# A change to a kernel

A Trainium2 kernel in raw Bass. Each change is traced through the code before it is run; then its result is given, and at the end why.

## The inputs

From the reference program:

~~~python
D_MODEL = 1024
BATCH = 1
SEQ = 256
DEPTH = 1
POOL_WINDOWS = (2, 4, 8, 16)
N_POOL_GROUPS = len(POOL_WINDOWS)
POOL_GROUP_DIM = D_MODEL // 8
POOL_WIDTH = N_POOL_GROUPS * POOL_GROUP_DIM
SSD_WIDTH = D_MODEL
SSD_HEAD_DIM = 64
SSD_HEADS = SSD_WIDTH // SSD_HEAD_DIM
SSD_GROUPS = 2
HEADS_PER_GROUP = SSD_HEADS // SSD_GROUPS
SSD_STATE = 128
SSD_CONV = 4
SSD_CHUNK = 128
CONV_DIM = SSD_WIDTH + 2 * SSD_GROUPS * SSD_STATE
MIX_WIDTH = POOL_WIDTH + SSD_WIDTH
IN_PROJ_DIM = POOL_WIDTH + SSD_WIDTH + CONV_DIM + SSD_HEADS
PEER_HEADS = 8
PEER_TOPK = 16
N_KEYS = 128
N_EXPERTS = N_KEYS * N_KEYS
D_KEY = 256
PEER_BLOCK = 128
N_MOD = 6
EPS = 1e-6
CHUNK = 64
LRU_WIDTH = D_MODEL
LRU_HEADS = 8
LRU_HEAD_DIM = LRU_WIDTH // LRU_HEADS
LRU_CONV = 4
LRU_C = 8.0
CONV_WIDTH = D_MODEL
CONV_GROUPS = 8
CONV_K = 3
N_BRANCHES = 2
IN_COLS = 2 * LRU_WIDTH + 3 * CONV_WIDTH + N_BRANCHES * D_MODEL
PEER_NKEYS = 128
PEER_N = PEER_NKEYS * PEER_NKEYS
PEER_DKEY = 256
def setup_inputs(seed=0):
    out = dict(first_inputs(seed))
    for name, value in second_inputs(seed + 1).items():
        if name != "x":
            out[name + "_2"] = value
    return out
def setup_inputs(seed=0):
    import zlib
    import numpy as np
    out = dict(_drawn_inputs(seed))
    spreads = {}
    factors = {'norm_mix': 2.856,
     'norm_ffn': 3.074,
     'pool_b': 3.633,
     'conv_b': 3.037,
     'ssd_norm': 3.465,
     'conv_a_b_2': 2.71,
     'b_a_2': 41.267,
     'b_x_2': 28.609,
     'final_g_2': 23.828,
     'd_skip': 19.202}
    for name, (base, spread) in spreads.items():
        noise = np.random.default_rng([zlib.crc32(name.encode()), seed]).standard_normal(out[name].shape)
        drawn = base * np.exp(spread * noise) if base else spread * noise
        out[name] = __import__('jax').numpy.asarray(drawn.astype(out[name].dtype))
    for name, factor in factors.items():
        out[name] = (out[name] * factor).astype(out[name].dtype)
    return out
~~~

## The kernel

This version passes the check below. Parts that the changes do not touch are left out, as marked.

~~~python
import numpy as np
import concourse.bass as bass
from concourse import mybir
from contextlib import ExitStack
P = 128
D = 1024
KC = D // P
T = 256
TT = T // P
POOL_W = (2, 4, 8, 16)
NPOOL = len(POOL_W)
SSD_TILES = 8
XBC_TILES = 12
HEADS = 16
# ... lines 15 to 20 left out
PH = 8
LISTS = 2 * PH
TOPK = 16
NKEYS = 128
# ... lines 25 to 27 left out
RING = 3
BLK = KC * P
# ... lines 30 to 41 left out
CIDENT, CONES, CMASK, CIOTA = 0, P, 2 * P, 3 * P
NCONST = 4 * P
def decoder_kernel(nc, A, out):
# ... lines 45 to 54 left out
    with ctx:
# ... lines 56 to 58 left out
        def S(name):
            if name not in sems:
                sems[name] = ctx.enter_context(nc.semaphore(name))
            return sems[name]
# ... lines 63 to 66 left out
        HC = KC // 2
        def normed(eng, tag, halves=2):
            eng.wait_ge(S("norm_done"), 2 * NORMED.index(tag) + halves)
        def split_ready(eng, tag, halves=2):
            eng.wait_ge(S("h_split"), 2 * SPLITS.index(tag) + halves)
# ... lines 72 to 76 left out
        ring = sb("ring", [P, RING, BLK])
# ... lines 78 to 96 left out
        ps_all = ctx.enter_context(nc.psum_tensor("ps", [P, 8, 512], fp32))
        PS = [ps_all[:, i, :] for i in range(8)]
        def xs_hi(c, n=1):
            return (w_hi, w_lo)[c // HC][:, :, :].rearrange("p a b -> p (a b)")[:, c % HC * T:(c % HC + n) * T]
        ident = cst[:, CIDENT:CIDENT + P]
        ones = cst[:, CONES:CONES + P]
# ... lines 103 to 107 left out
        def region(at, *shape):
            n = int(np.prod(shape))
            v = arena[:, at:at + n]
            if len(shape) == 2:
                return v.rearrange("p (a b) -> p a b", b=shape[1])
            if len(shape) == 3:
                return v.rearrange("p (a b c) -> p a b c", b=shape[1], c=shape[2])
            return v
        ADA_DVE = (0, 2, 3, 4, 5)
# ... lines 117 to 122 left out
        ada_acc = region(16384, 2, D)
# ... lines 124 to 131 left out
        w_dt = region(32612, KC, HEADS)
# ... lines 133 to 138 left out
        tok = region(12144, 5, HEADS)
# ... lines 140 to 143 left out
        pool_w = region(6656, NPOOL * P)
        pooled = region(9552, TT, NPOOL * P)
        band_a = region(10576, NPOOL, T)
        band_b = region(11600, NPOOL, P)
# ... lines 148 to 153 stand in the diff
        vv = region(20480, TT, LISTS, TOPK)
        ii = region(20992, TT, LISTS, TOPK).bitcast(u32)
        iif = region(21504, TT, LISTS, TOPK // 2).bitcast(fp16)
        tv = region(22016, TT, PH, TOPK)
# ... lines 158 to 178 left out
        xc = region(2080, KC, T)
# ... lines 180 to 182 left out
        ig = region(10272, KC, T)
# ... lines 184 to 192 left out
        wg2 = region(18496, 2, BLK)
        rows2 = region(31200, 2, T)
        ROW_BANKS = (0, 1, 6, 7)
        blocks = []
        def add(label, src, width=BLK, split=None):
            blocks.append((label, src, width, split))
        first = {}
        def mark(label):
            first[label] = len(blocks)
# ... lines 202 to 206 left out
        mark("w_in")
        for j in [*range(12, 24), *range(0, 12)]:
            add("w_in", A["w_in"][j], split="dve")
        def w_in_block(i):
            return first["w_in"] + i
        mark("w_out")
# ... lines 213 to 215 left out
        for kind, i in W_OUT:
            add("w_out", A[f"w_out_{kind}"][i])
        def w_out_block(kind, i):
            return first["w_out"] + W_OUT.index((kind, i))
        PAIRS = NKEYS // 2
        NBACK = PAIRS - 2
        def peer_blocks(l):
# ... lines 223 to 231 stand in the diff
        peer_blocks(0)
        mark("w_in2")
        SECT = 7
        NIN2 = SECT * KC
        GATE0 = 13
        EXP0 = GATE0 + KC - 1
        TANH0 = EXP0 + HC
        ROOT0 = TANH0 + HC + 1
        for s in range(NIN2):
            add("w_in2", A["w_in2"][s], split="dve")
        mark("w_out2")
        for m in range(KC):
            add("w_out2", A["w_out2"][m], split="dve")
        peer_blocks(1)
        def down_block_no(l, p):
            return first[f"exp{l}"] + 2 * p
# ... lines 248 to 264 left out
        def slot(n):
            return n % RING
        def x_tok(tt):
            return ring[:, slot(up_block_no(1, PAIRS) - 3 + tt), :]
# ... lines 269 to 273 left out
        def wait_parts(eng, n, at=None):
            eng.wait_ge(S(f"low{part_slot(n)}"), more_low(at) + (split_no[n] // RING + 1))
        def wait_slot(eng, n):
            m = n - RING
            if m >= 0:
                if blocks[m][3]:
                    wait_parts(eng, m)
                else:
                    eng.wait_ge(S("block_used"), m + 1)
        def make_high(act, m, at=None):
            act.wait_ge(S(f"block_in{slot(m)}"), more_in(at) + 16 * (m // RING + 1))
            if at:
                act.wait_ge(S("block_used"), more(at) + (m - RING + 1))
            elif last_split(m) is not None:
                act.wait_ge(S("block_used"), last_split(m) + 1)
            nc.scalar.activation(ring_hi[:, part_slot(m), :], ring[:, slot(m), :],
                                 ACT.Copy).then_inc(S("high"), 1)
        def make_low(eng, ns, n, at=None):
            eng.wait_ge(S("high"), more(at) + (split_no[n] + 1))
            ns.tensor_tensor(ring_lo[:, part_slot(n), :], ring[:, slot(n), :],
                             ring_hi[:, part_slot(n), :].bitcast(fp32), ALU.subtract)\
                .then_inc(S(f"low{part_slot(n)}"), 1)
        def full(eng, n):
            eng.wait_ge(S(f"block_in{slot(n)}"), 16 * (n // RING + 1))
        block = ctx.enter_context(nc.Block())
        @block.sync
        def _(sp):
# ... lines 301 to 304 left out
            def ada_direct_load(k):
                sp.dma_start(ada_direct[:, 2 * k:2 * k + 2, :].rearrange("p c n -> p (c n)"),
                             A["w_ada1"][:, 2 * k * D:2 * (k + 1) * D]).then_inc(S(f"ada_in1_{k}"), 16)
            def load(n, src, width):
                wait_slot(sp, n)
                sp.dma_start(ring[:, slot(n), 0:width], src).then_inc(S(f"block_in{slot(n)}"), 16)
            def experts(l):
                def table_load(name, i2, m, at=None):
# ... lines 313 to 318 left out
                    sp.dma_start(ring[:, slot(m), :], src).then_inc(S(f"block_in{slot(m)}"), 16)
# ... lines 320 to 339 left out
                if l == 1:
                    sp.dma_start(final_row, A["final_row"]).then_inc(S("x_back"), 16)
# ... lines 342 to 358 left out
                if l == 0:
                    sp.wait_ge(S("wf_ready0"), PAIRS)
                    sp.dma_start(xT[:, :, :], A["x_spill"]).then_inc(S("x_back"), 16)
                    return
                for tt in range(TT):
                    wait_parts(sp, up_block_no(1, PAIRS) - 3 + tt)
                    sp.dma_start(x_tok(tt), A["x_spill"].rearrange("p c t -> p (c t)")[:, tt * D:(tt + 1) * D])\
                        .then_inc(S("x_back"), 16)
            sp.dma_start(prm[:, :], A["prm"]).then_inc(S("prm_in"), 16)
            sp.dma_start(cst[:, :], A["cst"]).then_inc(S("cst_in"), 16)
            sp.dma_start(xT[:, :, :], A["xT"]).then_inc(S("x_in"), 16)
# ... lines 370 to 375 left out
            sp.dma_start(w_dt.rearrange("p c h -> p (c h)"), A["w_dt"]).then_inc(S("w_dt_in"), 16)
            load(2, *blocks[2][1:3])
            n = RING
            while n < len(blocks):
# ... lines 380 to 384 left out
                else:
                    load(n, src, width)
                    i = n - first["w_in"] - RING
                    if i == 11:
                        sp.wait_ge(S("ada_ps"), 1)
                        sp.wait_ge(S("ada_acc"), 1)
                        sp.dma_start(pool_w, A["pool_w"]).then_inc(S("pool_in"), 16)
                        sp.dma_start(region(10576, NPOOL * (T + P)), A["band"]).then_inc(S("pool_in"), 16)
                    if i == 20:
                        sp.wait_ge(S("conv_ready"), 1)
                        sp.wait_ge(S("dt_ps"), 1)
                        for k in range(4):
                            ada_load(2, k)
# ... lines 398 to 406 stand in the diff
                                     x_turned.rearrange("p a d -> p (a d)")).then_inc(S("x_out1"), 16)
                    b = n - first["w_out"]
                    if label == "w_out" and b == 2:
                        sp.wait_ge(S("ada_acc"), 2)
# ... lines 411 to 418 left out
                    if first["wq0"] < n <= first["wq0"] + 4:
                        if n == first["wq0"] + 1:
                            sp.wait_ge(S("w_out_evac"), KC)
                            sp.wait_ge(S("ada_acc"), 3)
                        ada_load(5, n - first["wq0"] - 1)
# ... lines 424 to 431 left out
        def _(pe):
            mm = nc.tensor.matmul
            def norm_sum(tag, bank=4):
                for c in range(KC):
                    if c % HC == 0:
                        pe.wait_ge(S("sq_ready"), 2 * HALVED.index(tag) + c // HC + 1)
                    last = mm(PS[bank][:, 0:T], ones, sq[:, c, :], start=(c == 0), stop=(c == KC - 1))
                last.then_inc(S("sumsq"), 1)
            def ada(s):
                i = ADA_DVE.index(s)
                pe.wait_ge(S("ada_acc"), i + 1)
                if i >= 2:
                    pe.wait_ge(S("mod_ready"), i + 1)
                for j in range(KC):
                    last = mm(PS[ADA_BANK[s]][:, j * ADA_COLS:(j + 1) * ADA_COLS],
                              ada_acc[:, i % 2, j * P:(j + 1) * P], ones[:, 0:ADA_COLS], start=True, stop=True)
                last.then_inc(S("ada_ps"), 1)
            def product(psum, stat, move, start, stop):
                (s_hi, s_lo), (m_hi, m_lo) = stat, move
                mm(psum, s_lo, m_hi, start=start, stop=False)
                mm(psum, s_hi, m_lo, start=False, stop=False)
# ... lines 453 to 460 stand in the diff
                    if chunk_sem:
                        pe.wait_ge(S(chunk_sem), chunk_base + c + 1)
                    move = (xs_hi(c), xs_lo[:, c, :]) if scaled else (h_hi[:, c, :], h_lo[:, c, :])
                    last = product(psum, parts(n, c * P, (c + 1) * P), move, c == 0, c == KC - 1)
                    if half_done and c == HC - 1:
                        last.then_inc(S(half_done), 1)
                last.then_inc(S("block_used"), 1)
            def split_pair(n, banks, chunk_sem, chunk_base=0):
                for k in range(2):
                    wait_parts(pe, n + k)
                for c in range(KC):
                    pe.wait_ge(S(chunk_sem), chunk_base + c + 1)
                    for k in range(2):
                        last = product(PS[banks[k]][:, 0:T], parts(n + k, c * P, (c + 1) * P),
                                       (h_hi[:, c, :], h_lo[:, c, :]), c == 0, c == KC - 1)
                        if c == KC - 1:
                            last.then_inc(S("block_used"), 1)
            def linear(n, psum, src):
                full(pe, n)
                for c in range(KC):
                    last = mm(psum, ring[:, slot(n), c * P:(c + 1) * P], src[:, c, :],
                              start=(c == 0), stop=(c == KC - 1))
                last.then_inc(S("block_used"), 1)
            def keep_warm(bank, count):
                for _ in range(count):
                    mm(PS[bank][:, 0:P], ident, ones, start=True, stop=True)
# ... lines 487 to 489 left out
            for j in range(KC):
                if j % 2 == 0:
                    pe.wait_ge(S(f"ada_in1_{j // 2}"), 16)
                for c in range(KC):
                    last = mm(PS[5 + j // 4][:, j % 4 * P:(j % 4 + 1) * P], ada_direct[:, j, c * P:(c + 1) * P],
# ... lines 495 to 499 left out
            def in_product(i):
                if i >= 3:
                    pe.wait_ge(S("w_in_evac"), i - 2)
                split_linear(w_in_block(i), PS[i % 3][:, 0:T])
            split_pair(w_in_block(0), (0, 1), "part_split")
            pe.wait_ge(S("w_dt_in"), 16)
            for c in range(KC):
                last = mm(PS[5][0:HEADS, 0:T], w_dt[:, c, :], hT[:, c, :], start=(c == 0), stop=(c == KC - 1))
# ... lines 508 to 513 left out
            for tt in range(TT):
                for g in range(NPOOL):
                    last = mm(PS[3 + tt][:, g * P:(g + 1) * P], u[:, g, tt * P:(tt + 1) * P],
# ... lines 517 to 522 left out
            for i, (row, c) in enumerate([(2, 0), (2, 1), (4, 0), (4, 1), (5, 0)]):
                last = nc.tensor.transpose(PS[7][:, P + i * HEADS:P + (i + 1) * HEADS],
# ... lines 525 to 553 left out
            def head_rows(h):
                if h >= len(ROW_BANKS):
                    pe.wait_ge(S("dec_ready"), h - len(ROW_BANKS) + 1)
                bank = PS[ROW_BANKS[h % 4]]
# ... lines 558 to 561 left out
                mm(bank[:, T:T + CH], pick_head, dts[:, 4, CH:], start=True, stop=True).then_inc(S("rows_ps"), 1)
# ... lines 563 to 567 left out
            def pool_rows(m):
# ... lines 569 to 580 left out
                if m % 2 == 1:
                    last.then_inc(S("block_used"), 1)
            pe.wait_ge(S("st_ready"), 1)
            for h in range(HEADS):
# ... lines 585 to 591 left out
                mm(dst[:, 0:CH], xdt[:, 0, pair], mdec[:, h % 2, 0:CH], start=True, stop=True)
                mm(dst[:, CH:2 * CH], xdt[:, 1, pair], mdec[:, h % 2, CH:2 * CH], start=True, stop=False)
                mm(dst[:, CH:2 * CH], stT[:, pair], cexp[:, h % 2, :],
                   start=False, stop=True).then_inc(S("y_ps"), 1)
                if h + 4 < HEADS:
                    head_rows(h + 4)
                if h == 3:
                    for g in range(NPOOL):
                        dst = PS[4 + g // 2][:, (g % 2) * T:(g % 2 + 1) * T]
                        mm(dst, pooled[:, 0, g * P:(g + 1) * P], band_a[:, g, :], start=True, stop=False)
                        last = mm(dst[:, P:], pooled[:, 1, g * P:(g + 1) * P], band_b[:, g, :], start=False, stop=True)
# ... lines 603 to 605 left out
                if h == HEADS - 2:
# ... lines 607 to 609 left out
            for c in range(KC):
                pe.wait_ge(S("chunk_sq"), c + 1)
                last = mm(PS[6][:, 0:T], ones, sq[:, c, :], start=(c == 0), stop=(c == KC - 1))
# ... lines 613 to 615 left out
                if c == 0:
                    pe.wait_ge(S("y_evac"), HEADS // 2 - 1)
                    full(pe, w_out_block("ssd", 0))
                last = mm(PS[SSD_BANK[0]][:, 0:T], ring[:, slot(w_out_block("ssd", 0)), c * P:(c + 1) * P], zs[:, c, :],
                          start=(c == 0), stop=(c == KC - 1))
            last.then_inc(S("block_used"), 1)
            def x_square_sum(c):
                pe.wait_ge(S("chunk_sq"), KC + c + 1)
                if c == 0:
                    pe.wait_ge(S("rms"), NORMS.index("ssd") + 1)
                last = mm(PS[6][:, 0:T], ones, sq[:, c, :], start=(c == 0), stop=(c == KC - 1))
                if c == KC - 1:
                    last.then_inc(S("sumsq"), 1)
            for m in range(1, KC):
                if m == 1:
                    pe.wait_ge(S("y_evac"), HEADS // 2)
# ... lines 632 to 644 left out
            def row_of(bank, col, tt, q):
                return mm(PS[bank][:, col:col + P], roots[:, tt, q:q + 1].to_broadcast([P, P]), ident,
                          start=True, stop=True)
            def square_sum(c, tt, rhs, bank):
                return mm(PS[bank][:, 0:rhs.shape[-1]], sq2[:, c, tt * P:(tt + 1) * P], rhs,
                          start=(c == 0), stop=(c == KC - 1))
            def peer(l):
                if l == 0:
                    split_pair(first["wq0"], (0, 1), "part_split", KC)
                for j in range(2 - 2 * l, LISTS):
# ... lines 655 to 661 stand in the diff
                    if l == 1 and j == 0:
                        pe.wait_ge(S("squares"), 2 + KC)
                        for tt in range(TT):
                            last = square_sum(KC - 1, tt, ones[:, 0:1], 4 + tt)
# ... lines 666 to 671 left out
                    if l == 1 and j == 8:
                        pe.wait_ge(S("rows_ready"), 2)
                        for tt in range(TT):
                            for f in range(2):
                                for k in range(4):
                                    last = nc.tensor.transpose(PS[4 + 2 * tt + f][:, k * P:(k + 1) * P],
                                                               xT[:, f * 4 + k, tt * P:(tt + 1) * P], ident)
                                last.then_inc(S("x_turn_ps"), 1)
                if l == 1:
                    split_ready(pe, "ffn1")
                    pe.wait_ge(S("x_turned"), 2 * TT)
                if l == 0:
# ... lines 684 to 702 stand in the diff
                    for k in range(2):
                        for i in range(turns[k]):
                            gates(GPP * (p - TOP) + k * turns[0] + i, 2 * GPP * 3 * at[0] if at else 0)
                        down_block(down_block_no(l, p), p, k, at)
                def gates(g, extra=0):
# ... lines 708 to 711 left out
                    for k in range(4):
                        for part in range(2):
                            last = mm(PS[half][:, k * P:(k + 1) * P],
# ... lines 715 to 727 left out
                for tt in range(TT):
                    pe.wait_ge(S(f"pick_ready{l}"), tt + 1)
                    for k in range(3):
                        last = nc.tensor.transpose(PS[2 + tt][:, k * P:(k + 1) * P], pick[:, tt, k, :], ident)
# ... lines 732 to 740 left out
                def up(m, p, at=None, start=False, stop=False):
                    pe.wait_ge(S(f"w_ready{l}"), more_pairs(at) + (p + 1))
                    for k in range(2):
# ... lines 744 to 753 left out
                        last.then_inc(S("block_used"), 1)
# ... lines 755 to 764 left out
                for tt in range(TT):
                    for q in range(2):
                        pe.wait_ge(S(f"ytok_ready{l}"), 2 * tt + q + 1)
                        for k in range(4):
                            last = nc.tensor.transpose(PS[4 + tt * 2 + q][:, k * P:(k + 1) * P],
                                                       ytok[:, tt, (q * 4 + k) * P:(q * 4 + k + 1) * P], ident)
                        last.then_inc(S(f"yT_ps{l}"), 1)
            peer(0)
            keep_warm(3, 15)
            for s in range(NIN2):
                if s >= KC + 4:
                    pe.wait_ge(S("in2_evac"), s - KC - 3)
                elif s >= 4:
                    pe.wait_ge(S("xa_evac"), s - 3)
# ... lines 779 to 785 stand in the diff
                        for c in range(KC):
                            last = square_sum(c, tt, sums_of[:, c, :], 4 + tt)
                    last.then_inc(S("ms_ps"), 1)
                if s == 2:
                    pe.wait_ge(S("root_ready"), 1)
# ... lines 791 to 794 left out
                if GATE0 <= s < GATE0 + KC:
                    j = s - GATE0
# ... lines 797 to 800 left out
                    if j >= 4:
                        pe.wait_ge(S("gate_evac"), j - 3)
                    for k in range(2):
                        a = (j % 4 * 2 + k) * P
                        last = mm(PS[4 + j % 4][:, k * T:(k + 1) * T], wg2[:, j // 4, a:a + P], xc[:, j, :],
                                  start=True, stop=True)
                    last.then_inc(S("gate_ps"), 1)
            for m in range(KC):
# ... lines 809 to 812 left out
                split_linear(first["w_out2"] + m, PS[m % 4][:, 0:T], chunk_sem="merged_split" if m == 0 else None)
                if m >= 1:
                    pe.wait_ge(S("squares"), 2 + m)
                    for tt in range(TT):
                        square_sum(m - 1, tt, ones[:, 0:1], 4 + tt)
            peer(1)
        @block.scalar
        def _(act):
            A_ = nc.scalar.activation
            def norm_act(tag, src, sem, vals, bank=4, first_blocks=None):
                for f in range(2):
                    act.wait_ge(S(sem), vals[f])
                    A_(sq[:, f * HC:(f + 1) * HC, :], src[:, f * HC:(f + 1) * HC, :], ACT.Square)\
                        .then_inc(S("sq_ready"), 1)
                if first_blocks is not None:
                    for k in range(RING):
                        make_high(act, first_blocks + k)
                act.wait_ge(S("sumsq"), NORMS.index(tag) + 1)
                A_(rstd, PS[bank][:, 0:T], ACT.Sqrt, bias=epsc[:, 0:1], scale=1.0 / D).then_inc(S("rms"), 1)
            def split_h(tag, src):
                for f in range(2):
                    normed(act, tag, f + 1)
                    A_(h_hi[:, f * HC:(f + 1) * HC, :], src[:, f * HC:(f + 1) * HC, :], ACT.Copy)\
                        .then_inc(S("h_high"), 1)
            def highs(n, count, evac):
                for j in range(count):
                    if j + RING < count:
                        make_high(act, n + j + RING)
# ... lines 841 to 846 left out
            for i in range(RING):
                make_high(act, w_in_block(i))
# ... lines 849 to 853 left out
            def evac_in(i):
                act.wait_ge(S("block_used"), w_in_block(i) + 1)
# ... lines 856 to 864 left out
                if i == 1:
                    act.wait_ge(S("dt_ps"), 1)
                    A_(dts[0:HEADS, 0, :], PS[5][0:HEADS, 0:T], ACT.Identity,
                       bias=prm[0:HEADS, COL["dt_bias"][0]:COL["dt_bias"][0] + 1]).then_inc(S("dt_evac"), 1)
                    act.wait_ge(S("dt_evac"), 1)
                    A_(dts[0:HEADS, 1, :], dts[0:HEADS, 0, :], ACT.Abs).then_inc(S("abs_done"), 1)
                    A_(lru_s[:, 1, :], col("lam", 0, 8), ACT.Abs).then_inc(S("abs_done"), 1)
                    act.wait_ge(S("abs_done"), 1)
                    A_(dts[0:HEADS, 1, :], dts[0:HEADS, 1, :], ACT.Exp, scale=-1.0).then_inc(S("exp_done"), 1)
# ... lines 874 to 877 left out
                if i == 4:
                    act.wait_ge(S("one_plus"), 1)
                    A_(dts[0:HEADS, 3, :], dts[0:HEADS, 2, :], ACT.Ln).then_inc(S("ln_done"), 1)
# ... lines 881 to 885 left out
                if i == 11:
                    act.wait_ge(S("acs_ready"), 1)
                    A_(dts[0:HEADS, 5, 0:CH], dts[0:HEADS, 4, 0:CH], ACT.Exp, scale=-1.0,
                       bias=dts[0:HEADS, 4, CH - 1:CH]).then_inc(S("dte_ready"), 1)
# ... lines 890 to 914 left out
            for h in range(HEADS):
# ... lines 916 to 929 left out
            act.wait_ge(S("sumsq"), NORMS.index("ssd") + 1)
            A_(rstd, PS[6][:, 0:T], ACT.Sqrt, bias=epsc[:, 0:1], scale=1.0 / D).then_inc(S("rms"), 1)
            def peer(l, x_sem):
                gelu = ACT.Gelu if l == 0 else ACT.Gelu_apprx_tanh
                if l == 0:
                    for m in range(KC):
                        if m == KC - 1:
                            make_high(act, first["wq0"])
                        act.wait_ge(S("w_out_evac"), m + 1)
                        A_(sq[:, m, :], xT[:, m, :], ACT.Square).then_inc(S("chunk_sq"), 1)
                    make_high(act, first["wq0"] + 1)
                    act.wait_ge(S("sumsq"), NORMS.index("ffn0") + 1)
                    A_(rstd, PS[6][:, 0:T], ACT.Sqrt, bias=epsc[:, 0:1], scale=1.0 / D).then_inc(S("rms"), 1)
                    act.wait_ge(S("mod_ready"), 5)
                    for c in range(KC):
# ... lines 945 to 947 left out
                        if c == 4:
                            make_high(act, first["wq0"] + 2)
                def evac_q(j):
                    if l == 0:
                        act.wait_ge(S("block_used"), first["wq0"] + j + 1)
# ... lines 953 to 960 left out
                        split_h("ffn1", hT[:, :, :])
                    elif 9 <= j < 9 + 2 * TT:
                        tt, f = (j - 9) // 2, (j - 9) % 2
                        act.wait_ge(S("x_turn_ps"), j - 8)
# ... lines 965 to 973 stand in the diff
                            last = A_(sc[:, tt, i:i + 4, :],
# ... lines 975 to 981 stand in the diff
                        for i in range(turns[k]):
                            gates(GPP * (p - TOP) + k * turns[0] + i, 2 * GPP * 3 * at[0] if at else 0)
                        make_high(act, m + RING + k, at)
                    act.wait_ge(S("block_used"), more(at) + (m + 2))
# ... lines 986 to 991 left out
                    dst = A[f"z{l}"][ds(more_pairs(at) + p, 1), :, :].rearrange("a p n -> (a p) n") if at \
                        else A[f"z{l}"][p]
# ... lines 994 to 1017 left out
                def weights_high(p, at=None, used=None):
                    act.wait_ge(S(f"wf_ready{l}"), more_pairs(at) + (p + 1))
                    if used is not None:
                        act.wait_ge(S("block_used"), more(at) + used)
                    A_(w_hi[:, p % 2, :], wf[:, p % 2, :], ACT.Copy).then_inc(S(f"w_high{l}"), 1)
                def up_pair(j, at=None):
                    m = up_block_no(l, j)
                    weights_high(j + 1, at, used=m)
                    make_high(act, m + RING, at)
                    if j < PAIRS - 2:
                        make_high(act, m + RING + 1, at)
# ... lines 1029 to 1039 left out
                if l == 0:
                    make_high(act, first["w_in2"])
# ... lines 1042 to 1052 left out
                for tt in range(TT):
                    for f in range(2):
                        if (tt, f) != (TT - 1, 1):
                            act.wait_ge(S("y_bank"), 2 * tt + f + 1)
                        else:
                            act.wait_ge(S("block_used"), up_block_no(l, PAIRS))
# ... lines 1059 to 1063 left out
            for c in range(KC):
                if c % HC == 0:
                    act.wait_ge(S("x_peer0"), c // HC + 1)
# ... lines 1067 to 1079 left out
            for s in range(2, NIN2):
# ... lines 1081 to 1083 left out
                else:
                    act.wait_ge(S("h_half"), 1)
                    act.wait_ge(S("merged"), HC)
                    A_(h_hi[:, 0:HC, :], gg[:, 0:HC, :], ACT.Copy).then_inc(S("merged_high"), HC)
                if s == 5:
                    split_h("mix2", hT[:, :, :])
                if sec > 0:
                    act.wait_ge(S("block_used"), w_in2_block(s) + 1)
# ... lines 1092 to 1096 left out
                if GATE0 <= s < GATE0 + KC:
# ... lines 1098 to 1100 left out
                    A_(ig[:, k, :], PS[4 + k % 4][:, T:2 * T], ACT.Sigmoid, bias=col("b_x", k))\
                        .then_inc(S("gate_evac"), 1)
                if EXP0 <= s < EXP0 + HC:
                    i = s - EXP0
                    if i == 0:
                        act.wait_ge(S("lam_ready"), 1)
                        act.wait_ge(S("gate_evac"), KC)
# ... lines 1108 to 1111 left out
                if TANH0 <= s < TANH0 + HC:
# ... lines 1113 to 1115 left out
                    if i % 2 == 1:
                        last.then_inc(S("th_ready"), 1)
# ... lines 1118 to 1122 left out
            A_(h_hi[:, HC:KC - 1, :], gg[:, HC:KC - 1, :], ACT.Copy).then_inc(S("merged_high"), KC - 1 - HC)
# ... lines 1124 to 1136 left out
        def _(dve):
            v = nc.vector
            counts = {}
            def link(ins, signal="dve_chain", by=1):
                counts[signal] = counts.get(signal, 0) + by
                ins.then_inc(S(signal), by)
                dve.wait_ge(S(signal), counts[signal])
            TTn, TS, STT = v.tensor_tensor, v.tensor_scalar, v.scalar_tensor_tensor
            def norm_dve(tag, src, dst, scale, shift=None):
                dve.wait_ge(S("rms"), NORMS.index(tag) + 1)
# ... lines 1147 to 1156 left out
            def split_low(tag, src):
                for f in range(2):
                    half = slice(f * HC, (f + 1) * HC)
                    dve.wait_ge(S("h_high"), 2 * SPLITS.index(tag) + f + 1)
# ... lines 1161 to 1319 left out
            for m in range(KC):
                dve.wait_ge(S("block_used"), w_out_block("pool", m // 2) + 1)
# ... lines 1322 to 1325 left out
            dve.wait_ge(S("rms"), NORMS.index("ssd") + 1)
            link(v.reciprocal(rstd, rstd))
            dve.wait_ge(S("pool_evac"), KC)
            for m in range(KC):
# ... lines 1330 to 1332 left out
                dve.wait_ge(S("block_used"), w_out_block("ssd", m) + 1)
# ... lines 1334 to 1362 left out
            def final():
                def scaled(tt):
# ... lines 1365 to 1370 left out
                for tt in range(TT):
                    for f in range(2):
                        if (tt, f) != (TT - 1, 1):
                            dve.wait_ge(S("y_bank"), 3 + 2 * tt + f + 1)
                        else:
                            dve.wait_ge(S("block_used"), up_block_no(1, PAIRS))
# ... lines 1377 to 1382 left out
                scaled(0)
                dve.wait_ge(S("squares"), final_squares + 4)
                link(TTn(roots[:, 1, 1:2], sums_of[:, 1, 0:1], sums_of[:, 1, 1:2], ALU.add), "root_ms")
                scaled(1)
# ... lines 1387 to 1390 left out
            def peer(l, scale, shift):
                wq = first[f"wq{l}"]
                if l == 0:
                    make_low(dve, v, wq + 1)
                    dve.wait_ge(S("rms"), NORMS.index("ffn0") + 1)
# ... lines 1396 to 1403 left out
                    for j in range(RING, LISTS):
                        make_low(dve, v, wq + j)
                        if j >= LISTS - KC:
                            ada_chunk(5, j - LISTS + KC)
                    ada_out(5)
                else:
# ... lines 1410 to 1418 left out
                    for j in range(LISTS):
                        dve.wait_ge(S("block_used"), wq + j + 1)
                        TTn(qT[:, j, :], PS[j % 4][:, 0:T], rstd, ALU.mult).then_inc(S("q_evac1"), 1)
                        if j + RING + 1 < LISTS:
# ... lines 1423 to 1434 left out
                def lows_to(count):
                    nonlocal lows
                    assert lows <= count
                    while lows < count:
                        low(down_block_no(l, 0) + lows)
                        lows += 1
                def pace(us):
                    nonlocal spent
                    spent += us
# ... lines 1444 to 1454 stand in the diff
                    link(v.tensor_copy(iif[:, tt, :, :], ii[:, tt, :, :]))
                    v4 = vv[:, tt, :, :].rearrange("p (h s) k -> p h s k", s=2)
                    TTn(cand[:, tt, :, 0:CROWN * TOPK].rearrange("p h (a b) -> p h a b", a=CROWN),
                        v4[:, :, 0, 0:CROWN][:, :, :, None].to_broadcast([P, PH, CROWN, TOPK]),
                        v4[:, :, 1, :][:, :, None, :].to_broadcast([P, PH, CROWN, TOPK]), ALU.add)
# ... lines 1460 to 1494 left out
                lows_to(max(lows, 2 * (TOP - 8) + RING))
# ... lines 1496 to 1501 left out
                lows_to(2 * TOP)
                for tt in range(TT):
                    dve.wait_ge(S(f"pickT_ps{l}"), tt + 1)
                    groups = slice(tt * 32, (tt + 1) * 32)
# ... lines 1506 to 1624 left out
            def used(s):
                dve.wait_ge(S("block_used"), first["w_in2"] + s + 1)
                lows2(min(s + RING, NIN2 + KC - 1))
            convs = 0
            for j in range(KC):
                dve.wait_ge(S("block_used"), first["w_in2"] + j + 1)
# ... lines 1631 to 1639 left out
                if j >= 6:
                    dve.wait_ge(S("xa_evac"), j)
                    conv_chunk(xc, xa, "conv_a_w", "conv_a_b", TAPS, convs, "xc_ready")
                    convs += 1
            dve.wait_ge(S("xa_evac"), KC)
            for s in range(KC, KC + 6):
                used(s)
                conv_chunk(xc, xa, "conv_a_w", "conv_a_b", TAPS, convs, "xc_ready")
# ... lines 1648 to 1654 left out
            for s in range(KC + 6, 2 * KC):
                used(s)
                for c in range(4 * (s - KC - 6), 4 * (s - KC - 6) + 4):
                    last = STT(xT[:, c, :], xT[:, c, :], col("norm_final", c), rows2[:, 0, :], ALU.mult, ALU.mult)
            link(last)
            for s in range(2 * KC, 3 * KC):
                j = s - 2 * KC
# ... lines 1662 to 1672 stand in the diff
                half = slice(f * HC, (f + 1) * HC)
                link(TTn(hs[:, half, :], av[:, half, :], av[:, half, :], ALU.mult))
            for f in range(2):
                used(26 + f)
                if f == 1:
                    used(28)
                dve.wait_ge(S("th_ready"), f + 1)
                half = slice(f * HC, (f + 1) * HC)
# ... lines 1681 to 1688 stand in the diff
                half = slice(f * HC, (f + 1) * HC)
                link(TTn(ig[:, half, :], ig[:, half, :], th[:, half, :], ALU.mult))
            for j in range(KC):
                if j % 2 == 0:
                    used(33 + j // 2)
                last = v.tensor_tensor_scan(hs[:, j, :], av[:, j, :], ig[:, j, :], 0.0, ALU.mult, ALU.add)
            link(last)
            for f in range(2):
                evacuated(37 + f)
                half = slice(f * HC, (f + 1) * HC)
                link(TTn(yb[:, half, :], yb[:, half, :], bb[:, half, :], ALU.mult))
            for f in range(2):
                evacuated(40 + f)
                half = slice(f * HC, (f + 1) * HC)
                link(TTn(hs[:, half, :], hs[:, half, :], sma[:, half, :], ALU.mult))
            for f in range(2):
                evacuated(44 + 4 * f)
                half = slice(f * HC, (f + 1) * HC)
# ... lines 1707 to 1714 left out
            def merged_low(a, b):
                dve.wait_ge(S("merged_high"), HC if b <= HC else b)
# ... lines 1717 to 1726 left out
            for m in range(KC):
                dve.wait_ge(S("block_used"), first["w_out2"] + m + 1)
# ... lines 1729 to 1731 left out
                if m == KC - 3:
                    make_low(dve, v, first["wq1"])
# ... lines 1734 to 1743 left out
def kernel(**inputs):
    import concourse.bacc as bacc
    from concourse.bass_utils import run_bass_kernel_spmd
    I = {k: np.asarray(v) for k, v in inputs.items()}
# ... lines 1748 to 1767 left out
    at, now = np.arange(T)[:, None], np.arange(T)[None, :]
# ... lines 1769 to 1773 left out
    keys0 = np.stack([I["sub_keys1"][0], I["sub_keys2"][0]], axis=1)
    keys1 = I["peer_subkeys_2"][0]
# ... lines 1776 to 1779 left out
    def keys(k):
# ... lines 1781 to 1804 left out
    feed, A = {}, {}
    for name, a in arrays.items():
        a = np.ascontiguousarray(a)
        feed[f"in_{name}"] = a
        A[name] = nc.dram_tensor(f"in_{name}", a.shape, mybir.dt.from_np(a.dtype), kind="ExternalInput").ap()
    out = nc.dram_tensor("out", (P, TT, D), mybir.dt.float32, kind="ExternalOutput").ap()
    for name, shape in (("z0", (NKEYS // 2, P, 512)), ("z1", (NKEYS // 2, P, 512)), ("x_spill", (P, KC, T))):
        A[name] = nc.dram_tensor(f"kept_{name}", shape, mybir.dt.float32, kind="Internal").ap()
# ... lines 1813 to 1816 left out
~~~

## The check

Each version is built for the chip and then run in the instruction-level simulator with its race detector on. The run must end, and the outputs must be finite and agree with the reference within bounds. A version can fail by a data race, a semaphore race, a deadlock, NaN or inf, wrong values, a read of memory that it has not written, or a refusal by the build. The simulator fills memory that was never written with NaN and refuses most reads of bytes that still belong to an earlier tile. The race detector takes semaphore waits and drains, with what follows from them, as order. Queue order serves between TensorE's matmuls and transposes, except in the row-tile case below; on another engine it does not order a compute instruction's write after an earlier compute instruction's read, whatever the distance. It also counts as data races, when nothing orders them, two engines on one PSUM bank and 32-partition quadrant, reads included; two matmuls from different row tiles of one tiling mode into one bank and quadrant; and two Pool instructions in which different Q7 cores both read or both write the same 16 partitions, the cores being counted from each operand's start partition. A wait on an engine's compute instruction covers its earlier compute instructions. Most reads of SBUF or PSUM bytes last written under another tensor's name are refused, padding included.

## Change 1, to the kernel above

~~~diff
--- before.py
+++ after.py
@@ -148,6 +148,7 @@
         qT = region(0, LISTS, T)
         sc = region(4096, TT, LISTS, NKEYS)
         sc2 = region(8192, TT, LISTS, NKEYS)
+        key_tiles = region(8192, LISTS, NKEYS)
         cand = region(12288, TT, PH, NCAND)
         cand2 = region(16384, TT, PH, NCAND)
         past = region(23552, TT, PH * TOPK)
@@ -223,9 +224,6 @@
             mark(f"wq{l}")
             for j in range(LISTS):
                 add("wq", A[f"wq{l}"][j], split="dve")
-            mark(f"keys{l}")
-            for j in range(2):
-                add("keys", A[f"keys{l}"][:, j * BLK:(j + 1) * BLK])
             mark(f"exp{l}")
             for i in range(4 * PAIRS):
                 add("exp", None, split="dve")
@@ -398,9 +396,15 @@
                     if n == first["w_in2"] + 6:
                         sp.wait_ge(S("ms_ps"), 1)
                         sp.dma_start(wg2, A["w_gates2"].rearrange("a p n -> p a n")).then_inc(S("wg2_in"), 16)
-                    if n == first["wq0"] + 6:
+                    if n == first["wq0"] + 14:
                         sp.wait_ge(S("w_out_evac"), KC)
                         sp.dma_start(A["x_spill"], xT[:, :, :]).then_inc(S("x_out0"), 16)
+                    if n == first["wq0"] + 12:
+                        sp.wait_ge(S("ada_acc"), ADA_DVE.index(4) + 1)
+                        sp.dma_start(key_tiles.rearrange("p a n -> p (a n)"), A["keys0"]).then_inc(S("keys_in"), 16)
+                    if n == first["wq1"] + 8:
+                        sp.wait_ge(S("th_ready"), 2)
+                        sp.dma_start(key_tiles.rearrange("p a n -> p (a n)"), A["keys1"]).then_inc(S("keys_in"), 16)
                     if n == first["wq1"] + 15:
                         sp.wait_ge(S("x_turned"), 2 * TT)
                         sp.dma_start(A["x_spill"].rearrange("p c t -> p (c t)"),
@@ -453,8 +457,13 @@
                 return mm(psum, s_hi, m_hi, start=False, stop=stop)
             def parts(n, a, b):
                 return ring_hi[:, part_slot(n), a:b], ring_lo[:, part_slot(n), a:b]
-            def split_linear(n, psum, at=None, tag=None, scaled=False, chunk_sem=None, chunk_base=0, half_done=None):
+            def small_product(bank):
+                mm(PS[bank][0:HEADS, 0:HEADS], ident[:, 0:HEADS], ones[:, 0:HEADS], start=True, stop=True)
+            def split_linear(n, psum, at=None, tag=None, scaled=False, chunk_sem=None, chunk_base=0, half_done=None,
+                             ahead=None):
                 wait_parts(pe, n, at)
+                if ahead is not None:
+                    small_product(ahead)
                 for c in range(KC):
                     if tag and c % HC == 0:
                         split_ready(pe, tag, c // HC + 1)
@@ -655,7 +664,7 @@
                     if j >= 4:
                         pe.wait_ge(S(f"q_evac{l}"), j - 3)
                     if l == 0:
-                        split_linear(first["wq0"] + j, PS[j % 4][:, 0:T])
+                        split_linear(first["wq0"] + j, PS[j % 4][:, 0:T], ahead=5 if j in (2, 8) else None)
                     else:
                         split_linear(first["wq1"] + j, PS[j % 4][:, 0:T], scaled=True,
                                      chunk_sem="xs_split" if j == 0 else None, chunk_base=KC)
@@ -684,19 +693,18 @@
                     ada(5)
                     pe.wait_ge(S("mod_ready"), 6)
                 pe.wait_ge(S(f"q_evac{l}"), LISTS)
+                pe.wait_ge(S("keys_in"), 16 * (l + 1))
                 for half in range(2):
-                    n = first[f"keys{l}"] + half
-                    full(pe, n)
                     for tt in range(TT):
                         for q in range(2):
                             for k in range(4):
                                 i = half * 8 + q * 4 + k
                                 last = mm(PS[(1 - tt) * 4 + half * 2 + q][:, k * P:(k + 1) * P],
                                           qT[:, i, tt * P:(tt + 1) * P],
-                                          ring[:, slot(n), (i % 8) * P:(i % 8 + 1) * P], start=True, stop=True)
-                    last.then_inc(S("block_used"), 1)
+                                          key_tiles[:, i, :], start=True, stop=True)
+                    last.then_inc(S("scores_ps"), 1)
                 def down_block(m, p, k, at=None):
-                    split_linear(m + k, PS[4 + p % 2][:, k * T:(k + 1) * T], at)
+                    split_linear(m + k, PS[4 + p % 2][:, k * T:(k + 1) * T], at, ahead=0 if (p, k) == (0, 0) else None)
                 def down_pair(p, at=None, turns=(0, 0)):
                     if p >= 2:
                         pe.wait_ge(S(f"act_done{l}"), more_pairs(at) + (p - 1))
@@ -779,7 +787,8 @@
                 last_block = s == NIN2 - 1
                 split_linear(first["w_in2"] + s, PS[s % 4][:, 0:T], tag="mix2" if s == KC else None,
                              scaled=s < KC, chunk_sem="xs_split" if s == 0 else None,
-                             half_done="h_half" if last_block else None)
+                             half_done="h_half" if last_block else None,
+                             ahead=7 if s in (GATE0 + KC + 2, GATE0 + KC + 9, GATE0 + KC + 18) else None)
                 if s == 1:
                     pe.wait_ge(S("squares"), 2)
                     for tt in range(TT):
@@ -965,9 +974,10 @@
                         A_(x_turned[:, tt, f * 512:(f + 1) * 512], PS[4 + 2 * tt + f][:, :], ACT.Copy)\
                             .then_inc(S("x_turned"), 1)
                 highs(first[f"wq{l}"], LISTS, evac_q)
-                make_high(act, down_block_no(l, 0))
+                for k in range(RING):
+                    make_high(act, down_block_no(l, 0) + k)
                 for half in range(2):
-                    act.wait_ge(S("block_used"), first[f"keys{l}"] + half + 1)
+                    act.wait_ge(S("scores_ps"), 2 * l + half + 1)
                     for tt in range(TT):
                         for q in range(2):
                             i = half * 8 + q * 4
@@ -975,7 +985,6 @@
                                       PS[(1 - tt) * 4 + half * 2 + q][:, :].rearrange("p (a n) -> p a n", a=4),
                                       ACT.Copy)
                     last.then_inc(S(f"sc_ready{l}"), 1)
-                    make_high(act, down_block_no(l, 0) + 1 + half)
                 def down_pair(p, at=None, turns=(0, 0)):
                     m = down_block_no(l, p)
                     for k in range(2):
@@ -1444,11 +1453,10 @@
                     if spent >= LOW_EVERY:
                         spent -= LOW_EVERY
                         lows_to(lows + 1)
-                lows_to(2)
+                lows_to(RING)
                 dve.wait_ge(S(f"sc_ready{l}"), 2)
                 if l == 1:
                     dve.wait_ge(S("x_out1"), 16)
-                lows_to(3)
                 for tt in range(TT):
                     top16(lambda r: sc[:, tt, r, :], lambda r: sc2[:, tt, r, :], lambda r: vv[:, tt, r, :],
                           lambda r: ii[:, tt, r, :], range(LISTS), 0.26, pace)
@@ -1662,11 +1670,6 @@
                 evacuated(s)
                 link(TTn(cbv[:, j, TAPS_B - 1:], cbv[:, j, TAPS_B - 1:], vb[:, j, :], ALU.mult))
                 conv_chunk(yb, cbv, "conv_b_w", None, TAPS_B, j)
-                if s == 22:
-                    dve.wait_ge(S("gate_evac"), KC)
-                    link(TTn(ig[:, 0:HC, :], ig[:, 0:HC, :], xc[:, 0:HC, :], ALU.mult))
-                if s == 23:
-                    link(TTn(ig[:, HC:, :], ig[:, HC:, :], xc[:, HC:, :], ALU.mult))
             for f in range(2):
                 used(24 + f)
                 dve.wait_ge(S("av_ready"), f + 1)
@@ -1681,8 +1684,11 @@
                 link(STT(th[:, half, :].rearrange("p a b -> p (a b)"), hs[:, half, :].rearrange("p a b -> p (a b)"),
                          1.0, th[:, half, :].rearrange("p a b -> p (a b)"), ALU.add, ALU.mult),
                      "mult_sq" if f == 1 else "dve_chain")
-            used(29)
-            used(30)
+            dve.wait_ge(S("gate_evac"), KC)
+            for f in range(2):
+                used(29 + f)
+                half = slice(f * HC, (f + 1) * HC)
+                link(TTn(ig[:, half, :], ig[:, half, :], xc[:, half, :], ALU.mult))
             for f in range(2):
                 used(31 + f)
                 dve.wait_ge(S("mult_ready"), f + 1)
~~~

### Trace

1. Hunks in order.
 - `key_tiles = region(8192, LISTS, NKEYS)`: 2048 words, 8192 to 10240, over the first half of `sc2`.
 - The two `keys` ring blocks per layer go, so later block numbers fall by 2 or 4.
 - SP: `x_out0` spill moves from `wq0`+6 to +14; keys DMAs at `wq0`+12 and `wq1`+8, on new `keys_in`.
 - PE: `small_product(bank)` writes [0:16, 0:16] of a bank, called after `wait_parts`: bank 5 at `wq0` j=2,8; bank 0 at down block 0; bank 7 at `w_in2` s=23, 30, 39.
 - Scores read `key_tiles`; `scores_ps` replaces `block_used`.
 - ACT makes three highs before the score copies; DVE makes three lows at once.
 - DVE: `ig *= xc` moves from s=22,23 to after `used(29)`, `used(30)`.

2. Key layout. The old read was block `half`, tile `i % 8`, loaded from column `half*BLK`. The new one is tile i over columns 0 to 2047. For i=0, 7, 8, 15 both give source columns 0, 896, 1024, 1920. Both matmul operands are in SBUF. Sizes agree.

3. Are keys landed before PE reads? `keys_in` gets 16 per DMA, and PE waits 16 and then 32. The second DMA is issued after the load of `wq1`+8, far behind PE's first wait, so the two DMAs never share an in-flight count. The Trainium skill says that the full 16 means all data landed.

4. Does the key write hit live bytes? In layer 0 the load of `wq0`+12 waits for the low of `wq0`+9, made by DVE after the norm, and SP waits `ada_acc` 4. `pooled` (9552 to 10576) was read by PE at head 3, long before. In layer 1 the load of `wq1`+8 waits for the low of `wq1`+5, which lies in DVE's q loop, so DVE's `th`, `ig` and layer 0 `sc2` accesses are behind it. The address of `x_turned` is left out and is not guessed at.

5. Does DVE overwrite keys too early? PE increments `scores_ps`; ACT waits `2*l + half + 1`, which is 1,2 then 3,4; its copies increment `sc_ready`; DVE waits for 2 before `top16`. The `sc2` writes follow the last key read.

6. Do three early highs deadlock? High of down 0..2 waits for `block_used` of `wq`+13..15 and for `block_in`. Those loads need lows of `wq`+13..15, made by DVE in the q loop. None of this needs scores. The `x_out0` spill at +14 waits only for `w_out_evac`. No cycle in printed lines.

7. Removed `block_used` increments leave with their blocks, so the absolute counts n+1 stay exact. `split_no` never counted the unsplit keys.

8. Bank 5 at `wq0` j=2 and 8. PE has passed `part_split`, which follows DVE's norm work and `w_out` evacuation. Q products and their ACT evacuation use banks 0 to 3. `ada(5)` comes after this loop. No printed reader of bank 5 is open there.

9. Bank 0 at down block 0. Scores with tt=1, half=0, q=0 sit in bank 0, and ACT reads them after making high of down 0. Does `wait_parts` cover that read? No. However, the block's own product writes bank 4, whose half-0 score copies were also after that high in the old code, so an explicit wait has to lie in the left-out lines before the pair. The printed completion signal of those copies is `sc_ready`, attached to the last copy of a half, which covers bank 0 as well. This closes by inference from an unseen wait.

10. Bank 7 at s=30 and 39. The gate of j=7 is evacuated in ACT's iteration 20. At s=30 PE waits `in2_evac` >= 19, meaning s=26 evacuated by ACT, after iteration 20. Ordered, and likewise s=39.

11. Bank 7 at s=23. PE writes the gate product j=7 into `PS[4 + 7 % 4]`, bank 7, after block s=20. ACT reads bank 7 in iteration 20, in `A_(ig[:, k, :], PS[4 + k % 4]...)`, partitions 0 to 127. What orders these reads before `small_product(7)`?
 - `in2_evac` >= s-11 = 12: count 1 is s=8, so 12 is s=19, before iteration 20's gate read.
 - `wait_parts` of block 23: its low is made by DVE in `used(20)`, through `lows2(min(20 + RING, ...))`, after high of 23. DVE has then waited for nothing from `gate_evac`.
 - High of 23 on ACT needs `block_used` of block 20. The call in the s loop is left out, but the surviving `else` stands before the evacuation and gate reads of the same iteration. With the distance RING matching `lows2`, high of 23 is made at the top of iteration 20, before the bank 7 reads.
 - PE has no `gate_evac` wait past j=7, whose wait is for 4.
 So the printed waits reach only evacuation 19 and, probably, the start of iteration 20. The write to bank 7, quadrant 0, is then unordered with the two Sigmoid reads of the gate product.

12. Could the wait removed from DVE have helped? `gate_evac` KC was at s=22, after `used(22)`, which makes low 25; even that would not cover block 23. Queue order on PE says nothing about ACT. The Trainium skill's PSUM page says that TensorE writing a bank and quadrant while ScalarE reads it is a collision.

13. The moved multiply: `gate_evac` KC is waited before it, and `ig *= th` still follows at 31+f. `xc` must live until s=30. `hs` is written at s=24; its address is left out, so an overlap cannot be judged.

14. Weighing: the keys path, counts and early highs hold in the printed lines. The weakest place is `small_product(7)` at s=23, three blocks behind the gate of j=7, with waits that reach evacuation 19. If the hidden high of block 23 lies before iteration 20's gate reads, as its position suggests, the detector reports a race on bank 7. A later high would save the version. The forecast is a data race.

Verdict before the run: it fails with a data race (chance of passing: 42 in 100).

### Result

The version failed with a data race.

~~~text
PsumBankConflict: PSUM bank conflict (core 0): PE WRITE(ps) and the earlier Activation READ(ps) both use PSUM bank 7, partitions 0-31, and nothing orders them: the earlier instruction is Activation instruction #793 and engine PE is only synchronized with Activation instructions through #790.
Prior Instruction I-12591 : ACT Activation out=[dt.float32@arena_set+12064:[[32768, 128], [1, 256]]] in=[dt.float32@ps_set+3840:[[4096, 128], [1, 256]], dt.float32@prm_set+229:[[270, 128], [1, 1]], 1, 0] func=ActivationFunctionType.Sigmoid  update:S[gate_evac]++1
Current Instruction I-6393 :  PE Matmult wait:S[low1]>=107 out=[dt.float32@ps_set+3584:[[4096, 16], [1, 16]]] in=[dt.float32@cst_set+128:[[512, 128], [1, 16]], dt.float32@cst_set:[[512, 128], [1, 16]]] start_tensor_calc=True stop_tensor_calc=True tile_size=(128, 32) tile_position=(0, 0) 
~~~

## Trying a fix

Step 11 found this fault. The output at `arena_set+12064` is `ig` chunk 7 and the input at `ps_set+3840` is bank 7, column 256: Activation #793. The `small_product(7)` of s=23 follows PE's `low1` wait, which reaches only #790. It needs `gate_evac` at KC first.

~~~diff
--- before.py
+++ after.py
@@ -785,4 +785,6 @@
                 elif s >= 4:
                     pe.wait_ge(S("xa_evac"), s - 3)
+                if s == GATE0 + KC + 2:
+                    pe.wait_ge(S("gate_evac"), KC)
                 last_block = s == NIN2 - 1
                 split_linear(first["w_in2"] + s, PS[s % 4][:, 0:T], tag="mix2" if s == KC else None,
~~~

The eighth `gate_evac` increment sits on the reported read itself and covers the earlier Sigmoid, so PE writes bank 7 after both. The gate product of j=7 was issued three blocks earlier, so no cycle shows in the printed lines. The products at s=30 and s=39 inherit the order. What remains is a hidden second fault: the moved `ig` multiply against `hs`, whose address is left out, or bank 0 and the keys in layer 1. A pass is likelier. Chance of passing: 82 in 100.

The patched version passed the check.

The pass confirms that `gate_evac` at `KC` orders the bank 7 write; the patched version was not run on a chip. The patch cures the fault. It also orders a little more than the fault needs: block 23's products, on bank 3, now also wait for the eighth gate's evacuation. Moving the filler to s = 25 should serve as well, since `in2_evac` >= 14 there reaches s = 21. That was not run, and the lines that raise `in2_evac` are left out. The change's other hunks were not tested alone.

## Why change 1 failed

The deciding rule, no two unordered engines on one bank and 32-partition quadrant, is in the check. Before the change PE had no printed write to bank 7 between gate j = 7 and the layer 1 peer, so no wait was needed there. The columns (0 to 15 against 256 to 511) are disjoint, yet the Trainium skill's PSUM page measures a collision there too: status 1004 and wrong reads. A chip is harmed if the two overlap in time; not run.

The trace in hindsight. The forecast was right, and step 11 decided it. Its place for the high of block 23 and the reach of `lows2` were guesses from left-out lines; synchronization through #790, short of #793, fits them. Steps 11 and 12 name `used(20)` and `used(22)` wrongly: the printed DVE loop over those s calls `evacuated(s)`, whose body is left out. Step 9 rested on an unseen wait for bank 0. Steps 4 and 13 left the addresses of `x_turned` and `hs` open. The patched version keeps those places, so the pass settles them for the checker, along with the keys path and the early highs. Step 10's s = 30 and 39 are settled for the patched version only, where the new wait precedes both.

To carry over. When a filler matmul is added to a PSUM bank, find the reads and writes of that bank and 32-partition quadrant by other engines. Show that each is ordered with the matmul: the waits that PE passes, with what follows from them, must cover an earlier access itself, not only an earlier evacuation or the operand's readiness, and a later access must wait for the matmul. Disjoint columns do not help.
